# Rebalancing the setup phase across Vector, Scalar, GpSimd and Tensor engines, and interleaving the block transposes with the u-projection

A Trainium2 kernel in raw Bass, reviewed for correctness before it was run.

## The reference

~~~python
import math
import jax, jax.numpy as jnp
from jax import lax
import numpy as np
D_MODEL = 1024
BATCH = 1
SEQ = 2048
DEPTH = 1
CHUNK = 64
MIX_WIDTH = D_MODEL
SSM_WIDTH = MIX_WIDTH // 2
POOL_WIDTH = MIX_WIDTH - SSM_WIDTH
SSM_GROUP = 16
SSM_GROUPS = SSM_WIDTH // SSM_GROUP
SSM_STATE = 64
POOL_WINDOWS = (2, 4, 8, 16)
POOL_GROUPS = len(POOL_WINDOWS)
POOL_GROUP_WIDTH = POOL_WIDTH // POOL_GROUPS
D_FF = ((8 * D_MODEL // 3 + 255) // 256) * 256
CONV_WIDTH = 3
N_MOD = 6
EPS = 1e-6
DT_MIN = 1e-3
DT_MAX = 1e-1
kernel_name = "hymba_s5_pool_convffn_block"
def rms_norm(x, g):
    xf = x.astype(jnp.float32)
    y = xf * lax.rsqrt(jnp.mean(xf * xf, axis=-1, keepdims=True) + EPS)
    return (y * g.astype(jnp.float32)).astype(x.dtype)
def modulate(h, shift, scale):
    return h * (1 + scale[:, None, :]) + shift[:, None, :]
def s5_mixer(u, lam_re, lam_im, log_dt, b_re, b_im, c_re, c_im, d_skip):
    f32 = jnp.float32
    bsz, seq, _ = u.shape
    n_chunks = seq // CHUNK
    lam = lax.complex(lam_re.astype(f32), lam_im.astype(f32))
    dt = jnp.exp(log_dt.astype(f32))[:, None]
    lam_bar = jnp.exp(lam * dt)
    b_mat = lax.complex(b_re.astype(f32), b_im.astype(f32))
    b_bar = ((lam_bar - 1) / lam)[..., None] * b_mat
    c_mat = lax.complex(c_re.astype(f32), c_im.astype(f32))
    d = d_skip.astype(f32).reshape(SSM_GROUPS, SSM_GROUP)
    u_chunks = u.astype(f32).reshape(bsz, n_chunks, CHUNK, SSM_GROUPS, SSM_GROUP)
    u_chunks = u_chunks.transpose(1, 0, 2, 3, 4)
    def combine(e1, e2):
        a1, b1 = e1
        a2, b2 = e2
        return a1 * a2, a2 * b1 + b2
    def chunk_step(state, u_c):
        bu = jnp.einsum('bcgh,gph->bcgp', u_c.astype(jnp.complex64), b_bar)
        bu = bu.at[:, 0].add(lam_bar * state)
        a = jnp.broadcast_to(lam_bar, bu.shape)
        _, xs = lax.associative_scan(combine, (a, bu), axis=1)
        y = jnp.einsum('bcgp,ghp->bcgh', xs, c_mat).real + d * u_c
        return xs[:, -1], y
    state0 = jnp.zeros((bsz, SSM_GROUPS, SSM_STATE), jnp.complex64)
    _, ys = lax.scan(chunk_step, state0, u_chunks)
    return ys.transpose(1, 0, 2, 3, 4).reshape(bsz, seq, SSM_WIDTH)
def multiscale_pool(p, w_pool, b_pool, pool_scale):
    f32 = jnp.float32
    bsz, seq, _ = p.shape
    pf = p.astype(f32)
    cs = jnp.concatenate([jnp.zeros((bsz, 1, POOL_WIDTH), f32), jnp.cumsum(pf, axis=1)], axis=1)
    pos = jnp.arange(1, seq + 1, dtype=f32)[None, :, None]
    pooled = []
    for gi, w in enumerate(POOL_WINDOWS):
        sl = slice(gi * POOL_GROUP_WIDTH, (gi + 1) * POOL_GROUP_WIDTH)
        cs_g = cs[:, :, sl]
        lagged = jnp.concatenate(
            [jnp.zeros((bsz, w - 1, POOL_GROUP_WIDTH), f32), cs_g[:, :seq + 1 - w]], axis=1)
        mean = (cs_g[:, 1:] - lagged) / jnp.minimum(pos, float(w))
        pooled.append(mean - pf[:, :, sl])
    z = jnp.stack(pooled, axis=2)
    z = jnp.einsum('blgc,gcd->blgd', z, w_pool) + b_pool
    return z.reshape(bsz, seq, POOL_WIDTH) * pool_scale
def causal_dwconv(h, w, b):
    ch = h.shape[-1]
    y = lax.conv_general_dilated(
        h, w[:, None, :].astype(h.dtype), window_strides=(1,),
        padding=[(CONV_WIDTH - 1, 0)], dimension_numbers=('NWC', 'WIO', 'NWC'),
        feature_group_count=ch)
    return y + b
def hybrid_layer(x, c, w_ada, b_ada, g_norm_mix, w_in, ssm_lam_re, ssm_lam_im, ssm_log_dt,
                 ssm_b_re, ssm_b_im, ssm_c_re, ssm_c_im, ssm_d, w_glu, b_glu, w_pool, b_pool,
                 pool_scale, w_out, g_norm_ffn, w_up, w_conv, b_conv, w_down):
    mod = jax.nn.silu(c) @ w_ada + b_ada
    sh1, sc1, gt1, sh2, sc2, gt2 = jnp.split(mod, N_MOD, axis=-1)
    h = modulate(rms_norm(x, g_norm_mix), sh1, sc1)
    z_in = h @ w_in
    u, p = z_in[..., :SSM_WIDTH], z_in[..., SSM_WIDTH:]
    y = jax.nn.gelu(s5_mixer(u, ssm_lam_re, ssm_lam_im, ssm_log_dt, ssm_b_re, ssm_b_im,
                             ssm_c_re, ssm_c_im, ssm_d))
    val, gate = jnp.split(y @ w_glu + b_glu, 2, axis=-1)
    y_ssm = val * jax.nn.sigmoid(gate)
    y_pool = multiscale_pool(p, w_pool, b_pool, pool_scale)
    mixed = jnp.concatenate([y_ssm, y_pool], axis=-1) @ w_out
    x = x + gt1[:, None, :] * mixed
    h = modulate(rms_norm(x, g_norm_ffn), sh2, sc2)
    v, g = jnp.split(h @ w_up, 2, axis=-1)
    g = causal_dwconv(g, w_conv, b_conv)
    x = x + gt2[:, None, :] * ((jax.nn.silu(g) * v) @ w_down)
    return x
def setup_inputs(seed: int = 0) -> dict:
    key = jax.random.key(seed)
    ks = jax.random.split(key, 32)
    def nrm(k, shape, scale):
        return jax.random.normal(k, shape, jnp.float32) * scale
    L = DEPTH
    G, P, H = SSM_GROUPS, SSM_STATE, SSM_GROUP
    n_idx = jnp.arange(P, dtype=jnp.float32)
    return {
        "x": nrm(ks[0], (BATCH, SEQ, D_MODEL), 1.0),
        "c": nrm(ks[1], (BATCH, D_MODEL), 1.0),
        "w_ada": nrm(ks[2], (L, D_MODEL, N_MOD * D_MODEL), D_MODEL ** -0.5),
        "b_ada": nrm(ks[3], (L, N_MOD * D_MODEL), 0.02),
        "g_norm_mix": 1.0 + nrm(ks[4], (L, D_MODEL), 0.02),
        "w_in": nrm(ks[5], (L, D_MODEL, MIX_WIDTH), D_MODEL ** -0.5),
        "ssm_lam_re": -0.5 + nrm(ks[6], (L, G, P), 0.01),
        "ssm_lam_im": math.pi * n_idx + nrm(ks[7], (L, G, P), 0.01),
        "ssm_log_dt": jax.random.uniform(ks[8], (L, G), jnp.float32,
                                         math.log(DT_MIN), math.log(DT_MAX)),
        "ssm_b_re": nrm(ks[9], (L, G, P, H), (2 * H) ** -0.5),
        "ssm_b_im": nrm(ks[10], (L, G, P, H), (2 * H) ** -0.5),
        "ssm_c_re": nrm(ks[11], (L, G, H, P), (2 * P) ** -0.5 * 4.0),
        "ssm_c_im": nrm(ks[12], (L, G, H, P), (2 * P) ** -0.5 * 4.0),
        "ssm_d": nrm(ks[13], (L, SSM_WIDTH), 1.0),
        "w_glu": nrm(ks[14], (L, SSM_WIDTH, 2 * SSM_WIDTH), SSM_WIDTH ** -0.5),
        "b_glu": nrm(ks[15], (L, 2 * SSM_WIDTH), 0.02),
        "w_pool": nrm(ks[16], (L, POOL_GROUPS, POOL_GROUP_WIDTH, POOL_GROUP_WIDTH),
                      POOL_GROUP_WIDTH ** -0.5),
        "b_pool": nrm(ks[17], (L, POOL_GROUPS, POOL_GROUP_WIDTH), 0.02),
        "pool_scale": 1.0 + nrm(ks[18], (L, POOL_WIDTH), 0.1),
        "w_out": nrm(ks[19], (L, MIX_WIDTH, D_MODEL), MIX_WIDTH ** -0.5),
        "g_norm_ffn": 1.0 + nrm(ks[20], (L, D_MODEL), 0.02),
        "w_up": nrm(ks[21], (L, D_MODEL, 2 * D_FF), D_MODEL ** -0.5),
        "w_conv": nrm(ks[22], (L, CONV_WIDTH, D_FF), CONV_WIDTH ** -0.5),
        "b_conv": nrm(ks[23], (L, D_FF), 0.02),
        "w_down": nrm(ks[24], (L, D_FF, D_MODEL), D_FF ** -0.5),
        "g_norm_final": 1.0 + nrm(ks[25], (D_MODEL,), 0.02),
    }
def reference(x, c, w_ada, b_ada, g_norm_mix, w_in, ssm_lam_re, ssm_lam_im, ssm_log_dt,
              ssm_b_re, ssm_b_im, ssm_c_re, ssm_c_im, ssm_d, w_glu, b_glu, w_pool, b_pool,
              pool_scale, w_out, g_norm_ffn, w_up, w_conv, b_conv, w_down, g_norm_final):
    for l in range(DEPTH):
        x = hybrid_layer(x, c, w_ada[l], b_ada[l], g_norm_mix[l], w_in[l], ssm_lam_re[l],
                         ssm_lam_im[l], ssm_log_dt[l], ssm_b_re[l], ssm_b_im[l], ssm_c_re[l],
                         ssm_c_im[l], ssm_d[l], w_glu[l], b_glu[l], w_pool[l], b_pool[l],
                         pool_scale[l], w_out[l], g_norm_ffn[l], w_up[l], w_conv[l],
                         b_conv[l], w_down[l])
    return rms_norm(x, g_norm_final)
_drawn_inputs = setup_inputs
def setup_inputs(seed=0):
    import zlib
    import numpy as np
    out = dict(_drawn_inputs(seed))
    spreads = {}
    factors = {'g_norm_mix': 6.071,
     'ssm_lam_re': 8.0,
     'b_glu': 8.0,
     'b_pool': 7.339,
     'g_norm_ffn': 4.52,
     'b_conv': 7.508,
     'g_norm_final': 2.798}
    for name, (base, spread) in spreads.items():
        noise = np.random.default_rng([zlib.crc32(name.encode()), seed]).standard_normal(out[name].shape)
        drawn = base * np.exp(spread * noise) if base else spread * noise
        out[name] = __import__('jax').numpy.asarray(drawn.astype(out[name].dtype))
    for name, factor in factors.items():
        out[name] = (out[name] * factor).astype(out[name].dtype)
    return out
~~~

## The kernel before

This version passed the check below.

Parts that the change does not touch are left out, as marked.

~~~python
import math
from contextlib import ExitStack
import numpy as np
import concourse.bass as bass
from concourse import mybir
F32 = mybir.dt.float32
F32R = mybir.dt.float32r
BF16 = mybir.dt.bfloat16
I32 = mybir.dt.int32
ALU = mybir.AluOpType
ACT = mybir.ActivationFunctionType
P = 128
D = 1024
SEQ = 2048
KD = D // P
SSM_W = 512
POOL_W = 512
G, H, NS = 32, 16, 64
CH = 8
HALF = SEQ // 2
NCH = HALF // CH
QG = 4
NQ = G // QG
WINDOWS = (2, 4, 8, 16)
HALO = 16
D_FF = 2816
NF = D_FF // P
TM = 256
TA = 256
TF = 1024
NP = SEQ // TF
EPS = 1e-6
MULT = [1, 2, 3, 4, 5, 6, 7, 8, 16, 32, 64, 128, 256, 512]
NM = len(MULT)
TWO_PI_PARTS = (6.28125, 0.0019350051879882812, 3.0198272e-07)
LN2_PARTS = (0.693359375, -2.12194440e-4)
ROUND = 12582912.0
# ... lines 38 to 50 left out
class Place:
    def __init__(self, nc, base):
        self.nc, self.base = nc, base
    def at(self, name, kib, shape, dtype=F32):
        size = int(np.prod(shape[1:])) * (2 if dtype == BF16 else 4)
        assert kib * 1024 + size <= SBUF_BYTES, name
        return self.nc.alloc_sbuf_tensor_at(name, list(shape), dtype, offset=self.base + int(kib * 1024))
SBUF_BYTES = 212000
# ... lines 59 to 62 left out
def prepare(nc, S, I):
# ... lines 64 to 66 left out
    ctx = ExitStack()
    kern = m.at("kern", 3, [H, G, P])
    zpad = m.at("zpad", 19, [H, G, 112])
    b_in = [m.at(f"b_in{i}", 59.25 + 2 * i, [P, G, H]) for i in range(2)]
    c_rows = m.at("c_rows", 63.25, [P, 2, 4, 2 * NS])
    c_t = m.at("c_t", 67.25, [P, 2, G, H])
    t5 = [m.at(f"t5_{i}", 71.25 + 2 * i, [P, G, H]) for i in range(2)]
# ... lines 74 to 77 left out
    y8 = m.at("y8", 80.75, [P, 8, G])
    gcol = m.at("norm_g", 81.75, [P, KD])
    csb = m.at("c_in", 82, [P, KD])
    d_t = m.at("d_t", 82.75, [H, G])
    sn, cs = S.sn, S.cs
# ... lines 83 to 90 left out
    lc = m.at("lc", 99, [P, 8, G])
    ls = m.at("ls", 100, [P, 8, G])
    wre = m.at("wre", 101, [P, 8, G])
    wim = m.at("wim", 102, [P, 8, G])
    sm = [m.at(f"sm{i}", 103 + 0.25 * i, [P, G]) for i in range(8)]
    tw = [m.at(f"tw{i}", 105 + 1.0 * i, [P, 8, G]) for i in range(2)]
    ekern = m.at("ekern", 107, [H, G, H])
    t5p = [m.at(f"t5p_{i}", 109 + 2 * i, [P, G, H]) for i in range(2)]
    isb = m.at("isb", 119, [P, G, P])
    cl = m.at("cl", 135, [P, G, 9, H])
    wt = [m.at(f"ada_w{i}", 153 + 4 * i, [P, D]) for i in range(4)]
    brow = m.at("ada_brow", 169, [1, 2048])
    arow = m.at("ada_row", 177, [1, 2048])
    it = m.at("it", 185, [P, G, CH, H])
    csl = S.csl
    ld_c, ld_small, ld_w, ld_g = sem("p_ld_c"), sem("p_ld_small"), [sem(f"p_ld_w{i}") for i in range(4)], sem("p_ld_g")
    c_ready, w_used = sem("p_c_ready"), sem("p_w_used")
    id_ready, lamt, ct_ready, ang_ready, sin_ready = sem("p_id"), sem("p_lamt"), sem("p_ct"), sem("p_ang"), sem("p_sin")
    ct_copied, it_ready, itt, it_copied = sem("p_ctc"), sem("p_it"), sem("p_itt"), sem("p_itc")
    kr, kr_copied, kr_done, cl_ready = sem("p_kr"), sem("p_krc"), sem("p_krd"), sem("p_cl")
    row_out, col_mm, zp_ready, xy_ready = (sem("p_" + n) for n in ("row", "colmm", "zp", "xy"))
    ld_b, ld_lam = sem("p_ldb"), sem("p_ldlam")
    it_ready_d = sem("p_itd")
    w_ada = I["w_ada"][0].rearrange("(p k) n -> p k n", k=KD)
    SP_TOK = 3
    junk = m.at("p_junk", 113, [P, D], BF16)
    block = ctx.enter_context(nc.Block())
    @block.sync
    def _(sp):
        sp.dma_start(csb[:], I["c"][0].rearrange("(p k) -> p k", k=KD)).then_inc(ld_c, 16)
        sp.dma_start(brow[:], I["b_ada"][0:1, 0:2048]).then_inc(ld_b, 16)
        for n in range(2 * KD):
            k, v = divmod(n, 2)
            if n >= 4:
                sp.wait_ge(w_used, n - 3)
            sp.dma_start(wt[n % 4][:], w_ada[:, k, v * D:(v + 1) * D]).then_inc(ld_w[n % 4], 16)
        for b in range(2):
            sp.dma_start(S.xb[b][:], S.x_v[b]).then_inc(S.ld_x[b], 16)
        for k in range(2):
            sp.dma_start(S.wraw[k][:], S.w_in[:, k, :]).then_inc(S.ld_w[k], 16)
    @block.scalar
    def _(act):
        d = act.dma_start
        for i, name in enumerate(("ssm_lam_re", "ssm_lam_im")):
            for dup in range(2):
                d(lam_rows[:, i, dup * NS:(dup + 1) * NS], I[name][0]).then_inc(ld_lam, 16)
        d(dt[:], I["ssm_log_dt"][0:1, :].to_broadcast([P, G])).then_inc(ld_lam, 16)
        for i, name in enumerate(("ssm_b_re", "ssm_b_im")):
            for dup in range(2):
                d(b_in[i][dup * NS:(dup + 1) * NS], I[name][0].rearrange("g p h -> p g h")).then_inc(ld_small, 16)
        for i, name in enumerate(("ssm_c_re", "ssm_c_im")):
            for dup in range(2):
                d(c_rows[:, i, :, dup * NS:(dup + 1) * NS],
                  I[name][0].rearrange("(a g) h p -> (g h) a p", a=4)).then_inc(ld_small, 16)
        d(d_t[:], I["ssm_d"][0].rearrange("(g h) -> h g", h=H), allow_slow_non_contiguous=True).then_inc(ld_small, 16)
        d(gcol[:], I["g_norm_mix"][0].rearrange("(p k) -> p k", k=KD)).then_inc(ld_g, 16)
        d(S.g_ffn[:], I["g_norm_ffn"][0].rearrange("(p k) -> p k", k=KD)).then_inc(ld_g, 16)
        act.wait_ge(ld_c, 16)
        nc.scalar.activation(csl[:], csb[:], ACT.Silu).then_inc(c_ready, 1)
        act.wait_ge(ang_ready, 1)
        nc.scalar.activation(sn[:], ang[:], ACT.Sin).then_inc(sin_ready, 1)
        nc.scalar.activation(cs[:], ang[:], ACT.Sin, scale=0.5).then_inc(sin_ready, 1)
        for i in range(2):
            act.wait_ge(ct_ready, 4 * (i + 1))
            nc.scalar.copy(c_t[:, i].rearrange("p g h -> p (g h)"), ps[1 + i][:]).then_inc(ct_copied, 1)
        act.wait_ge(zp_ready, 1)
        d(S.kpad[:, :, 0:112].rearrange("g h n -> h g n"), zpad[:]).then_inc(S.kpad_st, 16)
        act.wait_ge(w_used, 2 * KD)
        for i in range(4):
            last = nc.scalar.copy(arow[0:1, i * 512:(i + 1) * 512], ps[4 + i][0:1, :])
        last.then_inc(row_out, 1)
        squares(nc, S, act, 0, junk)
        for q in range(NQ):
            act.wait_ge(itt, 4 * (q + 1))
            nc.scalar.copy(isb[:, 4 * q:4 * q + 4, :].rearrange("p g n -> p (g n)"), ps[q % 2][:]).then_inc(it_copied, 1)
        act.wait_ge(it_copied, NQ)
        d(S.mats[:, 0, :], isb[:].rearrange("p g n -> p (g n)")).then_inc(S.mats_st, 16)
        act.wait_ge(cl_ready, 9)
        d(S.mats[:, 1, :].rearrange("p (g n) -> p g n", g=G), cl[:, :, 1:9, :].rearrange("p g t h -> p g (t h)")).then_inc(S.mats_st, 16)
        for q in range(NQ):
            act.wait_ge(kr, 4 * (q + 1))
            nc.scalar.copy(kern[:, 4 * q:4 * q + 4, :].rearrange("p g n -> p (g n)"), ps[2 + q % 2][0:H, :]).then_inc(kr_copied, 1)
        act.wait_ge(kr_done, 1)
        d(S.kpad[:, :, 112:240].rearrange("g h n -> h g n"), kern[:]).then_inc(S.kpad_st, 16)
    @block.gpsimd
    def _(pool):
        ch = S.chain_g.on(pool)
        nc.gpsimd.memset(S.ones[:], 1.0).then_inc(id_ready, 1)
        nc.gpsimd.memset(zpad[:], 0.0).then_inc(zp_ready, 1)
        ch.link(nc.gpsimd.memset(S.ident[:], 0.0))
        ch.link(nc.gpsimd.memset(S.swap[:], 0.0))
        nc.gpsimd.affine_select(out=S.ident[:], in_=S.ident[:], compare_op=ALU.not_equal, fill=1.0, base=0,
                                pattern=[[-1, P]], channel_multiplier=1).then_inc(id_ready, 1)
        ch.link(nc.gpsimd.affine_select(out=S.swap[:], in_=S.swap[:], compare_op=ALU.not_equal, fill=1.0, base=-NS,
                                        pattern=[[-1, P]], channel_multiplier=1))
        nc.gpsimd.affine_select(out=S.swap[:], in_=S.swap[:], compare_op=ALU.not_equal, fill=-1.0, base=NS,
                                pattern=[[-1, P]], channel_multiplier=1).then_inc(id_ready, 1)
        TT = nc.gpsimd.tensor_tensor
        pool.wait_ge(ld_small, 16 * 9)
        pool.wait_ge(xy_ready, 1)
        for s in range(SP_TOK, CH):
            k = CH - 1 - s
            ch.link(TT(t5p[0][:], b_in[0][:], x8[:, k, :].unsqueeze(2).to_broadcast([P, G, H]), ALU.mult))
            ch.link(TT(t5p[1][:], b_in[1][:], y8[:, k, :].unsqueeze(2).to_broadcast([P, G, H]), ALU.mult))
            ch.done(TT(it[:, :, s, :], t5p[0][:], t5p[1][:], ALU.add), it_ready, s - SP_TOK + 1)
    @block.vector
    def _(dve):
        ch = S.chain_v.on(dve)
        L = ch.link
        V = nc.vector
        TT, TS, STT = V.tensor_tensor, V.tensor_scalar, V.scalar_tensor_tensor
        def expf(out, x, n):
# ... lines 203 to 213 left out
            L(STT(out, p, 1.0, exi[:, 0:n].bitcast(F32), ALU.add, ALU.mult))
        dve.wait_ge(ld_lam, 16 * 5)
        dve.wait_ge(lamt, 2)
        L(V.tensor_copy(lam[:].rearrange("p i g -> p (i g)"), ps[0][:, 0:2 * G]))
# ... lines 218 to 269 left out
        TS(y9[im, 1:9], lc[im], -1.0, None, ALU.mult)
        V.memset(x9[re, 0], 1.0)
        V.memset(x9[im, 0], 0.0)
        V.memset(y9[re, 0], 0.0)
        L(V.memset(y9[im, 0], -1.0))
        dve.wait_ge(ld_small, 16 * 9)
        dve.wait_ge(ct_copied, 2)
        for tau in range(9):
            L(TT(t5[0][:], c_t[:, 0], x9[:, tau, :].unsqueeze(2).to_broadcast([P, G, H]), ALU.mult))
            L(TT(t5[1][:], c_t[:, 1], y9[:, tau, :].unsqueeze(2).to_broadcast([P, G, H]), ALU.mult))
            ch.done(TT(cl[:, :, tau, :], t5[0][:], t5[1][:], ALU.add), cl_ready, tau + 1)
        for s in range(SP_TOK):
            k = CH - 1 - s
            L(TT(t5[0][:], b_in[0][:], x8[:, k, :].unsqueeze(2).to_broadcast([P, G, H]), ALU.mult))
            L(TT(t5[1][:], b_in[1][:], y8[:, k, :].unsqueeze(2).to_broadcast([P, G, H]), ALU.mult))
            ch.done(TT(it[:, :, s, :], t5[0][:], t5[1][:], ALU.add), it_ready_d, s + 1)
        dve.wait_ge(ld_g, 32)
        dve.wait_ge(col_mm, 1)
        V.tensor_copy(S.b1[:], ps[4][:, 0:KD])
        STT(S.a1[:], ps[4][:, KD:2 * KD], 1.0, gcol[:], ALU.add, ALU.mult)
        normalise(nc, S, dve, L, 0)
        dve.wait_ge(kr_copied, NQ)
        L(TT(ekern[:], S.ident[0:H, 0:H].unsqueeze(1).to_broadcast([H, G, H]),
             d_t[:].unsqueeze(2).to_broadcast([H, G, H]), ALU.mult))
        TT(kern[:, :, 0:H], kern[:, :, 0:H], ekern[:], ALU.add).then_inc(kr_done, 1)
    @block.tensor
    def _(pe):
        T = nc.tensor
        pe.wait_ge(id_ready, 3)
        pe.wait_ge(ld_lam, 16 * 5)
        for i in range(2):
            T.transpose(ps[0][:, i * G:(i + 1) * G], lam_rows[:, i, :], S.ident[0:G, 0:G]).then_inc(lamt, 1)
        pe.wait_ge(ld_small, 16 * 9)
        for i in range(2):
            for a in range(4):
                T.transpose(ps[1 + i][:, a * P:(a + 1) * P], c_rows[:, i, a, :], S.ident[:]).then_inc(ct_ready, 1)
        pe.wait_ge(c_ready, 1)
        pe.wait_ge(ld_b, 16)
        for i in range(4):
            T.matmul(ps[4 + i][0:1, :], S.ones[0:1, 0:1], brow[0:1, i * 512:(i + 1) * 512], start=True, stop=False)
        for n in range(2 * KD):
            k, v = divmod(n, 2)
            pe.wait_ge(ld_w[n % 4], 16 * (n // 4 + 1))
            for r in range(2):
                last = T.matmul(ps[4 + 2 * v + r][0:1, :], csl[:, k:k + 1], wt[n % 4][:, r * 512:(r + 1) * 512], start=False, stop=k == KD - 1)
            last.then_inc(w_used, 1)
        pe.wait_ge(row_out, 1)
        for k in range(2 * KD):
            last = T.matmul(ps[4][:, k:k + 1], arow[0:1, bass.ds(k // KD * D + k % KD, P, step=KD)], S.ones[0:1, 0:1], start=True, stop=True)
        last.then_inc(col_mm, 1)
        pe.wait_ge(ct_copied, 2)
        pe.wait_ge(it_ready, CH - SP_TOK)
        pe.wait_ge(it_ready_d, SP_TOK)
        for q in range(NQ):
            if q >= 2:
                pe.wait_ge(it_copied, q - 1)
            for g in range(4 * q, 4 * q + 4):
                T.transpose(ps[q % 2][:, (g % 4) * P:(g % 4 + 1) * P], it[:, g].rearrange("p s h -> p (s h)"),
                            S.ident[:]).then_inc(itt, 1)
        pe.wait_ge(cl_ready, 9)
        for q in range(NQ):
            if q >= 2:
                pe.wait_ge(kr_copied, q - 1)
            for g in range(4 * q, 4 * q + 4):
                T.matmul(ps[2 + q % 2][0:H, (g % 4) * P:(g % 4 + 1) * P], it[:, g, CH - 1, :],
                         cl[:, g, 0:8, :].rearrange("p t h -> p (t h)"), start=True, stop=True).then_inc(kr, 1)
    ctx.close()
def rstd_steps(nc, link, out, ss, tmp, half_root):
    V = nc.vector
    m, r = tmp
    link(V.tensor_scalar(m, ss, 1.0 / D, EPS, ALU.mult, ALU.add))
    link(V.reciprocal(r, m))
    half_root(out, r)
    link(V.tensor_tensor(r, out, out, ALU.mult))
    link(V.tensor_tensor(r, r, m, ALU.mult))
    link(V.tensor_scalar(r, r, -0.5, 1.5, ALU.mult, ALU.add))
    link(V.tensor_tensor(out, out, r, ALU.mult))
def squares(nc, S, act, b, junk):
    NJ = TA // P
    act.wait_ge(S.ld_x[b % 2], 16 * (b // 2 + 1))
    if b:
        act.wait_ge(S.xn, NJ * b)
    for j in range(NJ):
        nc.scalar.activation(junk[:], S.xb[b % 2][:, j], ACT.Square, accum_out=S.st[:, 0, j:j + 1]).then_inc(S.sq, 1)
        act.wait_ge(S.sq, NJ * b + j + 1)
    act.wait_ge(S.root_in, b + 1)
    nc.scalar.activation(S.st[:, 1], S.st[:, 3], ACT.Sqrt).then_inc(S.root, 1)
def normalise(nc, S, dve, link, b):
    NJ = TA // P
    dve.wait_ge(S.sq, NJ * (b + 1))
    def half_root(out, r):
        nc.vector.tensor_copy(S.st[:, 3], r).then_inc(S.root_in, 1)
        dve.wait_ge(S.root, b + 1)
    rstd_steps(nc, link, S.st[:, 1], S.st[:, 0], (S.st[:, 2], S.st[:, 4]), half_root)
    for j in range(NJ):
        nc.vector.tensor_scalar(S.xb[b % 2][:, j], S.xb[b % 2][:, j], S.st[:, 1, j:j + 1], None, ALU.mult).then_inc(S.xn, 1)
def project(nc, S, I):
    m, ps, sem = S.map, S.ps, S.sem
    ctx = ExitStack()
    NJ = TA // P
    NBA = SEQ // TA
    xb, ld_x, ld_w, xn = S.xb, S.ld_x, S.ld_w, S.xn
    NR = 6
    wraw = S.wraw + [m.at(f"a_wraw{2 + i}", o, [P, D]) for i, o in enumerate((67.25, 71.25, 199, 203))]
# ... lines 374 to 379 left out
    ET = 32
# ... lines 381 to 383 left out
    ld_w = ld_w + [sem(f"a_ld_w{i}") for i in range(2, NR)]
    tr, fu, lo, mm_u, mm_p, ev_u, ev_p = (sem("a_" + n) for n in ("tr", "full", "lo", "mmu", "mmp", "ev_u", "ev_p"))
    u_st = [sem("a_ust0"), sem("a_ust1")]
    block = ctx.enter_context(nc.Block())
    @block.sync
    def _(sp):
        for k in range(2, KD):
# ... lines 391 to 394 left out
            sp.dma_start(wraw[k % NR][:], S.w_in[:, k, :]).then_inc(ld_w[k % NR], 16)
        for b in range(NBA):
            if b + 2 < NBA:
                sp.wait_ge(tr, KD * (b + 1))
                sp.dma_start(xb[b % 2][:], S.x_v[b + 2]).then_inc(ld_x[b % 2], 16)
            for j in range(NJ):
                n = NJ * b + j
                sp.wait_ge(ev_u, n + 1)
                sp.dma_start(S.u[n * P:(n + 1) * P, :], usb[n % 2][:]).then_inc(u_st[n % 2], 16)
        for i in range(2):
            sp.wait_ge(u_st[i], 16 * NBA * NJ // 2)
    @block.scalar
    def _(act):
# ... lines 408 to 410 left out
        def high(b, k):
            n = KD * b + k
            act.wait_ge(tr, n + 1)
            if n >= 2:
                act.wait_ge(lo, n - 1)
            nc.scalar.activation(full[k % 2][:], ps[k % 2][:, 0:TA], ACT.Identity, bias=S.b1[:, k:k + 1],
                                 scale=S.a1[:, k:k + 1]).then_inc(fu, 1)
        def evac(b):
            for j in range(NJ):
                n = NJ * b + j
                act.wait_ge(mm_u, n + 1)
                if n >= 2:
# ... lines 423 to 427 left out
        squares(nc, S, act, 1, junk)
        for b in range(NBA):
            if b + 1 < NBA:
                for k in range(KD):
                    high(b + 1, k)
            evac(b)
            if b + 2 < NBA:
                squares(nc, S, act, b + 2, junk)
    @block.gpsimd
    def _(pool):
        ch = S.chain_g.on(pool)
        L = ch.link
        Q = nc.gpsimd
        TT = Q.tensor_tensor
# ... lines 442 to 463 left out
    def _(dve):
        V = nc.vector
        ch = S.chain_v.on(dve)
        def low(b, k):
            n = KD * b + k
            dve.wait_ge(fu, n + 1)
            if b >= 2:
                dve.wait_ge(mm_p, 4 * (b - 1))
# ... lines 472 to 476 left out
        def evac(b):
            for j in range(4):
                dve.wait_ge(mm_p, 4 * b + j + 1)
                V.tensor_copy(S.pt[:, j, HALO + b * TA:HALO + (b + 1) * TA], ps[4 + j][:, 0:TA]).then_inc(ev_p, 1)
        for k in range(KD):
            wlow(k)
            low(0, k)
        normalise(nc, S, dve, ch.link, 1)
        dve.wait_ge(S.kpad_st, 32)
        V.memset(S.pt[:, :, 0:HALO], 0.0)
        dve.wait_ge(wlo_p, KD)
        for b in range(NBA):
            if b + 1 < NBA:
                for k in range(KD):
                    low(b + 1, k)
            if b + 2 < NBA:
                normalise(nc, S, dve, ch.link, b + 2)
            evac(b)
    @block.tensor
    def _(pe):
        T = nc.tensor
        def transposes(b):
            pe.wait_ge(xn, NJ * (b + 1))
            for k in range(KD):
                n = KD * b + k
                if n >= 2:
                    pe.wait_ge(fu, n - 1)
                for j in range(NJ):
                    last = T.transpose(ps[k % 2][:, j * P:(j + 1) * P], xb[b % 2][:, j, bass.ds(k, P, step=KD)], S.ident[:])
                last.then_inc(tr, 1)
        def output_u(b, j):
            if b:
                pe.wait_ge(ev_u, NJ * (b - 1) + j + 1)
            js = slice(j * P, (j + 1) * P)
            for k in range(KD):
                if j == 0:
                    pe.wait_ge(lo, KD * b + k + 1)
                    if b == 0:
                        pe.wait_ge(wlo_u, k + 1)
                last = three(nc, ps[2 + j][:], hh[b % 2][:, k, js], hl[b % 2][:, k, js], wh[:, k, 0:SSM_W],
                             wl[:, k, 0:SSM_W], k == 0, k == KD - 1)
            last.then_inc(mm_u, 1)
        def output_p(b, j):
            if b:
                pe.wait_ge(ev_p, 4 * (b - 1) + j + 1)
            elif j == 0:
                pe.wait_ge(wlo_p, KD)
            cs = slice(SSM_W + j * P, SSM_W + (j + 1) * P)
            for k in range(KD):
                last = three(nc, ps[4 + j][:, 0:TA], wh[:, k, cs], wl[:, k, cs], hh[b % 2][:, k, :], hl[b % 2][:, k, :],
                             k == 0, k == KD - 1)
            last.then_inc(mm_p, 1)
        transposes(0)
        for b in range(NBA):
            output_u(b, 0)
            if b + 1 < NBA:
                transposes(b + 1)
            output_u(b, 1)
            for j in range(4):
                output_p(b, j)
    ctx.close()
def scan(nc, S, I):
    m, ps, sem = S.map, S.ps, S.sem
    ctx = ExitStack()
    NQ2 = 2 * NQ
    W = QG * NCH
    tm = m.at("s_t", 71, [P, G, P])
    im = m.at("s_i", 87, [P, G, P])
    om = m.at("s_o", 103, [P, G, P])
    ec, es = S.ec, S.es
    us = m.at("s_u", 151, [P, CH, SSM_W])
    yh = [m.at(f"s_y{i}", 167 + 4 * i, [P, CH, P]) for i in range(2)]
    ut = [m.at(f"s_ut{i}", 175 + 2 * i, [P, W]) for i in range(4)]
    ss = m.at("s_s", 183, [P, W])
    bb = m.at("s_b", 185, [P, QG, NCH])
    zz = [m.at(f"s_z{i}", 187 + 2 * i, [P, QG, NCH]) for i in range(2)]
    xx = [m.at(f"s_x{i}", 191 + 2.0625 * i, [P, QG, NCH + 1]) for i in range(2)]
    uq = m.at("s_uq", 195.125, [P, QG, CH, H])
    pl = [m.at(f"s_pl{i}", 197.125 + 4.0625 * i, [P, HALO + HALF]) for i in range(2)]
# ... lines 556 to 559 left out
    UH = SSM_W // 2
# ... lines 561 to 568 left out
    def _(sp):
# ... lines 570 to 586 left out
        for c in range(2):
            sp.wait_ge(u_q, (c + 1) * NQ // 2)
            load_u(1, c)
    def turns(flip, swap, swap_back, enter, leave, back):
        def do(step, i):
            if 0 <= i < NQ2:
                step(i)
        for i in range(-2, NQ2 + 2):
            do(flip, i + 2)
# ... lines 596 to 601 left out
    def _(pe):
        T = nc.tensor
        def flip(i):
# ... lines 605 to 607 left out
            for g in range(QG):
                last = T.transpose(ps[0][:, g * P:(g + 1) * P], uq[:, g].rearrange("p t h -> p (t h)"), S.ident[:])
            last.then_inc(tr_u, 1)
        def enter(i):
            if i in (0, NQ // 2):
                pe.wait_ge(ld_i[i // (NQ // 2)], 16)
            pe.wait_ge(ut_c, i + 1)
            if i:
                pe.wait_ge(m_used, i)
            for g in range(QG):
                last = T.matmul(ps[1][:, g * P:(g + 1) * P], im[:, i % NQ * QG + g, :], ut[i % 4][:, g * P:(g + 1) * P],
                                start=True, stop=True)
            last.then_inc(s_mm, 1)
# ... lines 621 to 630 left out
        def leave(i):
            if i in (0, NQ // 2):
                pe.wait_ge(ld_m[i // (NQ // 2)], 16 * (CH + 1))
            pe.wait_ge(x_ready, i + 1)
            if i >= 2:
                pe.wait_ge(y_act, i - 1)
            for g in range(QG):
                gg = i % NQ * QG + g
                o = ps[4 + i % 2][:, g * P:(g + 1) * P]
                T.matmul(o, ut[i % 4][:, g * P:(g + 1) * P], tm[:, gg, :], start=True, stop=False)
                last = T.matmul(o, xx[i % 2][:, g, 0:NCH], om[:, gg, :], start=False, stop=True)
            last.then_inc(y_mm, 1)
        def back(i):
# ... lines 644 to 646 left out
            for r in range(2):
                if i > 1:
                    pe.wait_ge(y_c, i - 1 + r - 1)
                for t in range(4):
                    last = T.transpose(ps[6 + r][:, t * P:(t + 1) * P], yh[(i // 2) % 2][:, 4 * r + t, :], S.ident[:])
                last.then_inc(y_tr, 1)
        turns(flip, swap, swap_back, enter, leave, back)
    @block.scalar
    def _(act):
        def gather(i):
            half, q = divmod(i, NQ)
            if q % (NQ // 2) == 0:
                act.wait_ge(ld_u[q // (NQ // 2)], 16 * (half + 1))
            if i:
                act.wait_ge(tr_u, i)
# ... lines 662 to 685 left out
        def back(i):
            if i % 2 == 0:
                return
            half, q = divmod(i, NQ)
            for r in range(2):
                act.wait_ge(y_tr, i - 1 + r + 1)
# ... lines 692 to 696 left out
    def _(dve):
        V = nc.vector
        ch = S.chain_v.on(dve)
        L = ch.link
        TT = V.tensor_tensor
        f = "p g n -> p (g n)"
        def trig(i):
            gs = slice(i % NQ * QG, (i % NQ + 1) * QG)
            return gs, ec[:, gs, :].rearrange(f), es[:, gs, :].rearrange(f)
        def scan_item(i):
# ... lines 707 to 716 left out
            for g in range(QG):
                gg = i % NQ * QG + g
                last = V.tensor_tensor_scan(zz[i % 2][:, g, :], S.rad8[:, gg:gg + 1].to_broadcast([P, NCH]),
                                            zz[i % 2][:, g, :], carry[:, gg:gg + 1], ALU.mult, ALU.add)
            last.then_inc(z_ready, 1)
        def turn_on(i):
# ... lines 723 to 732 left out
            V.tensor_copy(carry[:, gs].unsqueeze(2), x[:, :, NCH:NCH + 1]).then_inc(x_ready, 1)
            if i + 1 == NQ:
                dve.wait_ge(x_ready, NQ)
        L(V.memset(carry[:], 0.0))
        dve.wait_ge(count, 4)
# ... lines 738 to 740 left out
    def _(pool):
        ch = S.chain_g.on(pool)
        L = ch.link
        Q = nc.gpsimd
# ... lines 745 to 765 left out
def mix(nc, S, I):
    m, ps, sem = S.map, S.ps, S.sem
    KG = SSM_W // P
    KM = KD
    NBM = SEQ // TM
# ... lines 771 to 782 left out
    VECS = (3, 4, 2, 5)
    NT = KD + 1
    SV = 4 * NBM // len(VECS)
    SU = SV - 2
    NW = KG + KM
    ld_g, ld_wp = [sem(f"m_ld{i}") for i in range(4)], sem("m_ldwp")
    whi, wlo, wlo_d, yhi, ylo, mm, sg, ys, pmm, pev = (
        sem("m_" + n) for n in ("whi", "wlo", "wlod", "yhi", "ylo", "mm", "sg", "ys", "pmm", "pev"))
# ... lines 791 to 794 left out
    def raw_of(n):
        return n if n < KG else n % 2
    def raw_landed(n):
        return ld_g[raw_of(n)], 16 * (1 if n < KG else 2 + (n - KG) // 2)
    def weight_of(n):
        return (gh, gl, n) if n < KG else (S.oh, S.ol, n - KG)
    def tiles(slot):
        v, i = divmod(slot, SV)
# ... lines 803 to 807 left out
    def _(sp):
# ... lines 809 to 811 left out
        def load_w(n):
            if n >= KG:
                used = n - KG + 1 if n < KG + 2 else n - 1
                sp.wait_ge(whi, used)
                sp.wait_ge(wlo, used)
                sp.wait_ge(wlo_d, min(used, KG))
            sp.dma_start(raw[raw_of(n)][:], wg[:, n] if n < KG else wo[:, n - KG]).then_inc(ld_g[raw_of(n)], 16)
        def load_a(n):
            v, k = divmod(n, NT)
# ... lines 821 to 823 left out
            if k < KD:
                sp.dma_start(wt[n % 2][:], w_ada[:, k, c]).then_inc(ld_a[n % 2], 16)
            else:
                sp.dma_start(wt[n % 2][0:1, :], I["b_ada"][0:1, c]).then_inc(ld_a[n % 2], 16)
        for n in range(KG):
# ... lines 829 to 876 left out
    def _(pool):
        for n in range(NW):
            h, l, k = weight_of(n)
            c = slice(512 if n < KG else 0, D)
            pool.wait_ge(whi, n + 1)
            nc.gpsimd.tensor_tensor(l[:, k, c], raw[raw_of(n)][:, c], h[:, k, c].bitcast(F32), ALU.subtract).then_inc(wlo, 1)
    @block.vector
    def _(dve):
        V = nc.vector
# ... lines 886 to 891 left out
        def ada_tile(n):
            v, k = divmod(n, NT)
            dve.wait_ge(ld_a[n % 2], 16 * (n // 2 + 1))
            if k == 0:
                if v == 3:
                    dve.wait_ge(g_st, 16)
                ins = V.tensor_scalar(ada[:], wt[n % 2][:], S.csl[:, 0:1], None, ALU.mult)
            elif k < KD:
                ins = V.scalar_tensor_tensor(ada[:], wt[n % 2][:], S.csl[:, k:k + 1], ada[:], ALU.mult, ALU.add)
            else:
                ins = V.tensor_tensor(ada[0:1, :], ada[0:1, :], wt[n % 2][0:1, :], ALU.add)
            ins.then_inc(a_used, 1)
            dve.wait_ge(a_used, n + 1)
        def ada_out(v):
# ... lines 906 to 908 left out
            elif v == 1:
                last = V.scalar_tensor_tensor(S.a2[:], ps[6][:, 0:KD], 1.0, S.g_ffn[:], ALU.add, ALU.mult)
            else:
                V.tensor_copy(ada[0:1, 0:512], ps[6][0:1, :])
                last = V.tensor_copy(ada[0:1, 512:D], ps[7][0:1, :])
# ... lines 914 to 918 left out
        for b in range(NBM):
# ... lines 920 to 922 left out
            for t in range(4):
# ... lines 924 to 928 left out
                V.scalar_tensor_tensor(S.yt[:, t, bs], ps[2 * (i % 2)][:, 0:TM], col[:, t:t + 1], sig[i % 2][:], ALU.add,
                                       ALU.mult).then_inc(ys, 1)
                if i and i % SV == 0:
                    ada_out(i // SV - 1)
                for n in tiles(i):
# ... lines 934 to 936 left out
    def _(pe):
        T = nc.tensor
# ... lines 939 to 976 left out
def ffn(nc, S, I):
    m, ps, sem = S.map, S.ps, S.sem
    ctx = ExitStack()
    NT = TF // P
    NO = 2 * NT
    NM = SEQ // P
    KM = KD
# ... lines 984 to 1029 left out
    V, A, T, Q = nc.vector, nc.scalar, nc.tensor, nc.gpsimd
    KP = 6
# ... lines 1032 to 1067 left out
    def _(sp):
        for i in range(3):
            sp.dma_start(crow[i * NF:(i + 1) * NF, :], I["w_conv"][0, i].rearrange("(j p) -> j p", p=P)).then_inc(ld_cw, 16)
        sp.dma_start(crow[3 * NF:4 * NF, :], I["b_conv"][0].rearrange("(j p) -> j p", p=P)).then_inc(ld_cw, 16)
        sp.dma_start(gb[:], S.gates[0:1, :].to_broadcast([P, D])).then_inc(ld_b, 16)
        def load_x(n):
            if n >= 2:
# ... lines 1075 to 1081 left out
        def unit(i, src):
            sp.dma_start(slot[i][:] if len(src.shape) == 2 else slot[i][:].rearrange("p (k n) -> p k n", k=KD), src).then_inc(ld_s[i], 16)
        def load_u(pas, j, freed, between=None):
            for part in (1, 0):
# ... lines 1086 to 1115 left out
        for pas in range(NP):
# ... lines 1117 to 1131 left out
            if pas == 0:
# ... lines 1133 to 1136 left out
                sp.wait_ge(h_st, 16 * NM)
                sp.dma_start(gt[:], S.gates[1:2, :].to_broadcast([P, D])).then_inc(ld_g, 16)
                sp.dma_start(gf[:], I["g_norm_final"].rearrange("(a d) -> a d", a=1).to_broadcast([P, D])).then_inc(ld_g, 16)
            with sp.Fori(0, NF // 2 - 1) as it:
                load_u(pas, 2 * it + 2, freed_of(pas, 2 * it + 2))
# ... lines 1142 to 1145 left out
    def _(act):
# ... lines 1147 to 1156 left out
        def transposed(n):
            act.wait_ge(tr, n + 1)
            if n:
                act.wait_ge(h_st, 16 * n)
# ... lines 1161 to 1175 left out
        def hidden(pas, j, b, guard):
            J = pas * NF + j
# ... lines 1178 to 1183 left out
            for t in range(2):
                act.wait_ge(cvd, 2 * J + t + 1)
                A.activation(cv[t][:], cv[t][:], ACT.Silu, bias=cj[b][:, 3:4]).then_inc(sil, 1)
            for t in range(2):
                act.wait_ge(prod, 2 * J + t + 1)
# ... lines 1189 to 1244 left out
    def _(pool):
# ... lines 1246 to 1251 left out
        def up_low(pas, j, b):
            for part in (1, 0):
                pool.wait_ge(uhi, 2 * (pas * NF + j) + (1 if part else 2))
                Q.tensor_tensor(ul[b][:, part].rearrange("p k n -> p (k n)"), slot[1 - part][:],
                                uh[b][:, part].rearrange("p k n -> p (k n)").bitcast(F32), ALU.subtract).then_inc(ulo, 1)
# ... lines 1257 to 1264 left out
        for pas in range(NP):
# ... lines 1266 to 1269 left out
            if pas == 1:
                pool.wait_ge(ld_g, 32)
            if pas:
                tail(pas - 1, 0)
# ... lines 1274 to 1286 left out
    def _(dve):
# ... lines 1288 to 1290 left out
        V.memset(halo[:], 0.0)
        dve.wait_ge(ld_b, 16)
        def residual(n):
            dve.wait_ge(ld_x[n % 2], 16 * (n // 2 + 1))
# ... lines 1295 to 1301 left out
        def normalise(n):
# ... lines 1303 to 1308 left out
            if n:
                dve.wait_ge(tr, n)
            V.tensor_scalar(xn[:], xt[n % 2][:], c[1], None, ALU.mult).then_inc(xnr, 1)
        def transposed(n):
            dve.wait_ge(tr, n + 1)
            if n:
                dve.wait_ge(h_st, 16 * n)
# ... lines 1316 to 1337 left out
        def conv(pas, j, b):
            J = pas * NF + j
            V.tensor_copy(cj[b][:].unsqueeze(2), cw[:, :, bass.ds(j, 1)])
            V.tensor_copy(gs[:, 0:2], halo[:, bass.ds(j, 1), :]).then_inc(chn, 1)
            dve.wait_ge(chn, 5 * J + 1)
            for t in range(2):
# ... lines 1344 to 1349 left out
                V.scalar_tensor_tensor(cv[t][:], gs[:, o + 2:o + 514], cj[b][:, 2:3], cv[t][:], ALU.mult, ALU.add).then_inc(cvd, 1)
            V.tensor_copy(halo[:, bass.ds(j, 1), :], gs[:, TF:TF + 2]).then_inc(hal, 1)
        def gate(pas, j, b):
            J = pas * NF + j
# ... lines 1354 to 1364 left out
        def tail_residual(pas, g):
            for t in range(4 * g, 4 * g + 4, 2):
                if t == 0 and pas == 0:
                    dve.wait_ge(ld_g, 32)
                ch.link(V.tensor_tensor(acc[:, t], acc[:, t], gt[:], ALU.mult))
                V.tensor_tensor(acc[:, t], acc[:, t], residual_of(dve, pas, t), ALU.add).then_inc(t1[0], 1)
# ... lines 1371 to 1406 left out
    def _(pe):
# ... lines 1408 to 1417 left out
        def flip(n):
# ... lines 1419 to 1422 left out
            for k in range(KD):
                last = T.transpose(ps[6 + k // 4][:, k % 4 * P:(k % 4 + 1) * P], xn[:, bass.ds(k, P, step=KD)], S.ident[:])
            last.then_inc(tr, 1)
        for n in range(NM):
            project_out(n)
            if n == 0:
                pe.wait_ge(ld_cw, 64)
                T.transpose(ps[6][:, 0:4 * NF], crow[:], S.ident[0:4 * NF, 0:4 * NF]).then_inc(cwt, 1)
                pe.wait_ge(cw_ok, 1)
            if n:
# ... lines 1433 to 1435 left out
        def up(pas, j, b, first):
            J = pas * NF + j
            for part, out, done, free in ((1, 0, upg, gev), (0, 2, upv, prod)):
                pe.wait_ge(ulo, 2 * J + (1 if part else 2))
                for t in range(2):
                    if not first:
# ... lines 1442 to 1452 left out
        def down(pas, j, b, first):
            J = pas * NF + j
# ... lines 1455 to 1478 left out
def build(nc, I, debug=None):
    S = Shared()
    base = (nc.sbuf_base + 63) // 64 * 64
    slab = nc.alloc_sbuf_tensor("slab", [P, (SBUF_BYTES + 64) // 4], F32)
    S.map = Place(nc, base)
    ctx = ExitStack()
    S.sem = lambda name: ctx.enter_context(nc.semaphore(name))
    S.ps = [nc.alloc_psum_tensor(f"bank{i}", [P, 512], F32) for i in range(8)]
# ... lines 1487 to 1496 left out
    def dram(name, shape):
        if debug is not None and name in debug:
            return debug[name]
        return nc.dram_tensor(name, list(shape), F32).ap()
# ... lines 1501 to 1524 left out
_INS = ["x", "c", "w_ada", "b_ada", "g_norm_mix", "w_in", "ssm_lam_re", "ssm_lam_im", "ssm_log_dt", "ssm_b_re",
        "ssm_b_im", "ssm_c_re", "ssm_c_im", "ssm_d", "w_glu", "b_glu", "w_pool", "b_pool", "pool_scale", "w_out",
        "g_norm_ffn", "w_up", "w_conv", "b_conv", "w_down", "g_norm_final"]
def kernel(**inputs):
# ... lines 1529 to 1534 left out
    for name in _INS:
        a = _np.ascontiguousarray(inputs[name])
        arrays[f"in_{name}"] = a
        handles[name] = nc.dram_tensor(f"in_{name}", a.shape, _mybir.dt.from_np(a.dtype), kind="ExternalInput").ap()
    handles["out"] = nc.dram_tensor("out_0", (1, SEQ, D), _mybir.dt.float32, kind="ExternalOutput").ap()
# ... lines 1540 to 1543 left out
~~~

## The change

The setup phase should finish sooner. The adaptive-norm matmuls start before the C transposes, the small B/C loads queue behind the Silu, and two more token slices of `it` move from Vector to GpSimd. The PSUM evacuations of `isb` and `kern` are split so that Scalar takes even `q` and Vector odd `q`, with a new semaphore `copied_d` for Vector's half. In `project`, each transpose of the next block is issued between the accumulation steps of the last `output_u` tile, so that the Tensor engine works while Scalar drains the transpose banks.

~~~diff
--- before.py
+++ after.py
@@ -108,12 +108,12 @@
     id_ready, lamt, ct_ready, ang_ready, sin_ready = sem("p_id"), sem("p_lamt"), sem("p_ct"), sem("p_ang"), sem("p_sin")
     ct_copied, it_ready, itt, it_copied = sem("p_ctc"), sem("p_it"), sem("p_itt"), sem("p_itc")
     kr, kr_copied, kr_done, cl_ready = sem("p_kr"), sem("p_krc"), sem("p_krd"), sem("p_cl")
     row_out, col_mm, zp_ready, xy_ready = (sem("p_" + n) for n in ("row", "colmm", "zp", "xy"))
-    ld_b, ld_lam = sem("p_ldb"), sem("p_ldlam")
+    ld_b, ld_lam, copied_d = sem("p_ldb"), sem("p_ldlam"), sem("p_copied_d")
     it_ready_d = sem("p_itd")
     w_ada = I["w_ada"][0].rearrange("(p k) n -> p k n", k=KD)
-    SP_TOK = 3
+    SP_TOK = 1
     junk = m.at("p_junk", 113, [P, D], BF16)
     block = ctx.enter_context(nc.Block())
     @block.sync
     def _(sp):
@@ -134,20 +134,20 @@
         for i, name in enumerate(("ssm_lam_re", "ssm_lam_im")):
             for dup in range(2):
                 d(lam_rows[:, i, dup * NS:(dup + 1) * NS], I[name][0]).then_inc(ld_lam, 16)
         d(dt[:], I["ssm_log_dt"][0:1, :].to_broadcast([P, G])).then_inc(ld_lam, 16)
+        d(gcol[:], I["g_norm_mix"][0].rearrange("(p k) -> p k", k=KD)).then_inc(ld_g, 16)
+        d(S.g_ffn[:], I["g_norm_ffn"][0].rearrange("(p k) -> p k", k=KD)).then_inc(ld_g, 16)
+        act.wait_ge(ld_c, 16)
+        nc.scalar.activation(csl[:], csb[:], ACT.Silu).then_inc(c_ready, 1)
         for i, name in enumerate(("ssm_b_re", "ssm_b_im")):
             for dup in range(2):
                 d(b_in[i][dup * NS:(dup + 1) * NS], I[name][0].rearrange("g p h -> p g h")).then_inc(ld_small, 16)
         for i, name in enumerate(("ssm_c_re", "ssm_c_im")):
             for dup in range(2):
                 d(c_rows[:, i, :, dup * NS:(dup + 1) * NS],
                   I[name][0].rearrange("(a g) h p -> (g h) a p", a=4)).then_inc(ld_small, 16)
         d(d_t[:], I["ssm_d"][0].rearrange("(g h) -> h g", h=H), allow_slow_non_contiguous=True).then_inc(ld_small, 16)
-        d(gcol[:], I["g_norm_mix"][0].rearrange("(p k) -> p k", k=KD)).then_inc(ld_g, 16)
-        d(S.g_ffn[:], I["g_norm_ffn"][0].rearrange("(p k) -> p k", k=KD)).then_inc(ld_g, 16)
-        act.wait_ge(ld_c, 16)
-        nc.scalar.activation(csl[:], csb[:], ACT.Silu).then_inc(c_ready, 1)
         act.wait_ge(ang_ready, 1)
         nc.scalar.activation(sn[:], ang[:], ACT.Sin).then_inc(sin_ready, 1)
         nc.scalar.activation(cs[:], ang[:], ACT.Sin, scale=0.5).then_inc(sin_ready, 1)
         for i in range(2):
@@ -159,16 +159,17 @@
         for i in range(4):
             last = nc.scalar.copy(arow[0:1, i * 512:(i + 1) * 512], ps[4 + i][0:1, :])
         last.then_inc(row_out, 1)
         squares(nc, S, act, 0, junk)
-        for q in range(NQ):
+        for q in range(0, NQ, 2):
             act.wait_ge(itt, 4 * (q + 1))
             nc.scalar.copy(isb[:, 4 * q:4 * q + 4, :].rearrange("p g n -> p (g n)"), ps[q % 2][:]).then_inc(it_copied, 1)
-        act.wait_ge(it_copied, NQ)
+        act.wait_ge(it_copied, NQ // 2)
+        act.wait_ge(copied_d, NQ // 2)
         d(S.mats[:, 0, :], isb[:].rearrange("p g n -> p (g n)")).then_inc(S.mats_st, 16)
         act.wait_ge(cl_ready, 9)
         d(S.mats[:, 1, :].rearrange("p (g n) -> p g n", g=G), cl[:, :, 1:9, :].rearrange("p g t h -> p g (t h)")).then_inc(S.mats_st, 16)
-        for q in range(NQ):
+        for q in range(0, NQ, 2):
             act.wait_ge(kr, 4 * (q + 1))
             nc.scalar.copy(kern[:, 4 * q:4 * q + 4, :].rearrange("p g n -> p (g n)"), ps[2 + q % 2][0:H, :]).then_inc(kr_copied, 1)
         act.wait_ge(kr_done, 1)
         d(S.kpad[:, :, 112:240].rearrange("g h n -> h g n"), kern[:]).then_inc(S.kpad_st, 16)
@@ -287,9 +288,16 @@
         dve.wait_ge(col_mm, 1)
         V.tensor_copy(S.b1[:], ps[4][:, 0:KD])
         STT(S.a1[:], ps[4][:, KD:2 * KD], 1.0, gcol[:], ALU.add, ALU.mult)
         normalise(nc, S, dve, L, 0)
-        dve.wait_ge(kr_copied, NQ)
+        for q in range(1, NQ, 2):
+            dve.wait_ge(itt, 4 * (q + 1))
+            V.tensor_copy(isb[:, 4 * q:4 * q + 4, :].rearrange("p g n -> p (g n)"), ps[q % 2][:]).then_inc(copied_d, 1)
+        for q in range(1, NQ, 2):
+            dve.wait_ge(kr, 4 * (q + 1))
+            V.tensor_copy(kern[:, 4 * q:4 * q + 4, :].rearrange("p g n -> p (g n)"), ps[2 + q % 2][0:H, :]).then_inc(copied_d, 1)
+        dve.wait_ge(kr_copied, NQ // 2)
+        dve.wait_ge(copied_d, NQ)
         L(TT(ekern[:], S.ident[0:H, 0:H].unsqueeze(1).to_broadcast([H, G, H]),
              d_t[:].unsqueeze(2).to_broadcast([H, G, H]), ALU.mult))
         TT(kern[:, :, 0:H], kern[:, :, 0:H], ekern[:], ALU.add).then_inc(kr_done, 1)
     @block.tensor
@@ -298,12 +306,8 @@
         pe.wait_ge(id_ready, 3)
         pe.wait_ge(ld_lam, 16 * 5)
         for i in range(2):
             T.transpose(ps[0][:, i * G:(i + 1) * G], lam_rows[:, i, :], S.ident[0:G, 0:G]).then_inc(lamt, 1)
-        pe.wait_ge(ld_small, 16 * 9)
-        for i in range(2):
-            for a in range(4):
-                T.transpose(ps[1 + i][:, a * P:(a + 1) * P], c_rows[:, i, a, :], S.ident[:]).then_inc(ct_ready, 1)
         pe.wait_ge(c_ready, 1)
         pe.wait_ge(ld_b, 16)
         for i in range(4):
             T.matmul(ps[4 + i][0:1, :], S.ones[0:1, 0:1], brow[0:1, i * 512:(i + 1) * 512], start=True, stop=False)
@@ -312,8 +316,13 @@
             pe.wait_ge(ld_w[n % 4], 16 * (n // 4 + 1))
             for r in range(2):
                 last = T.matmul(ps[4 + 2 * v + r][0:1, :], csl[:, k:k + 1], wt[n % 4][:, r * 512:(r + 1) * 512], start=False, stop=k == KD - 1)
             last.then_inc(w_used, 1)
+            if n == KD:
+                pe.wait_ge(ld_small, 16 * 9)
+                for i in range(2):
+                    for a in range(4):
+                        T.transpose(ps[1 + i][:, a * P:(a + 1) * P], c_rows[:, i, a, :], S.ident[:]).then_inc(ct_ready, 1)
         pe.wait_ge(row_out, 1)
         for k in range(2 * KD):
             last = T.matmul(ps[4][:, k:k + 1], arow[0:1, bass.ds(k // KD * D + k % KD, P, step=KD)], S.ones[0:1, 0:1], start=True, stop=True)
         last.then_inc(col_mm, 1)
@@ -321,16 +330,16 @@
         pe.wait_ge(it_ready, CH - SP_TOK)
         pe.wait_ge(it_ready_d, SP_TOK)
         for q in range(NQ):
             if q >= 2:
-                pe.wait_ge(it_copied, q - 1)
+                pe.wait_ge(copied_d if q % 2 else it_copied, q // 2)
             for g in range(4 * q, 4 * q + 4):
                 T.transpose(ps[q % 2][:, (g % 4) * P:(g % 4 + 1) * P], it[:, g].rearrange("p s h -> p (s h)"),
                             S.ident[:]).then_inc(itt, 1)
         pe.wait_ge(cl_ready, 9)
         for q in range(NQ):
             if q >= 2:
-                pe.wait_ge(kr_copied, q - 1)
+                pe.wait_ge(copied_d if q % 2 else kr_copied, q // 2 + (NQ // 2 if q % 2 else 0))
             for g in range(4 * q, 4 * q + 4):
                 T.matmul(ps[2 + q % 2][0:H, (g % 4) * P:(g % 4 + 1) * P], it[:, g, CH - 1, :],
                          cl[:, g, 0:8, :].rearrange("p t h -> p (t h)"), start=True, stop=True).then_inc(kr, 1)
     ctx.close()
@@ -494,22 +503,24 @@
             evac(b)
     @block.tensor
     def _(pe):
         T = nc.tensor
-        def transposes(b):
-            pe.wait_ge(xn, NJ * (b + 1))
-            for k in range(KD):
-                n = KD * b + k
-                if n >= 2:
-                    pe.wait_ge(fu, n - 1)
-                for j in range(NJ):
-                    last = T.transpose(ps[k % 2][:, j * P:(j + 1) * P], xb[b % 2][:, j, bass.ds(k, P, step=KD)], S.ident[:])
-                last.then_inc(tr, 1)
+        def transpose(b, k):
+            n = KD * b + k
+            if k == 0:
+                pe.wait_ge(xn, NJ * (b + 1))
+            if n >= 2:
+                pe.wait_ge(fu, n - 1)
+            for j in range(NJ):
+                last = T.transpose(ps[k % 2][:, j * P:(j + 1) * P], xb[b % 2][:, j, bass.ds(k, P, step=KD)], S.ident[:])
+            last.then_inc(tr, 1)
         def output_u(b, j):
             if b:
                 pe.wait_ge(ev_u, NJ * (b - 1) + j + 1)
             js = slice(j * P, (j + 1) * P)
             for k in range(KD):
+                if j == NJ - 1 and b + 1 < NBA:
+                    transpose(b + 1, k)
                 if j == 0:
                     pe.wait_ge(lo, KD * b + k + 1)
                     if b == 0:
                         pe.wait_ge(wlo_u, k + 1)
@@ -525,14 +536,13 @@
             for k in range(KD):
                 last = three(nc, ps[4 + j][:, 0:TA], wh[:, k, cs], wl[:, k, cs], hh[b % 2][:, k, :], hl[b % 2][:, k, :],
                              k == 0, k == KD - 1)
             last.then_inc(mm_p, 1)
-        transposes(0)
+        for k in range(KD):
+            transpose(0, k)
         for b in range(NBA):
-            output_u(b, 0)
-            if b + 1 < NBA:
-                transposes(b + 1)
-            output_u(b, 1)
+            for j in range(NJ):
+                output_u(b, j)
             for j in range(4):
                 output_p(b, j)
     ctx.close()
 def scan(nc, S, I):
~~~

## The check

The check is the build for the chip, then a run in the instruction-level simulator with its race detector on. The run must end, and the outputs must be finite and agree with the reference within bounds. The ways it can end:

A. it passes
B. a data race: two accesses to the same memory (SBUF, PSUM or DRAM) that nothing orders, a PSUM bank conflict among them
C. a semaphore race: a wait that different increments can meet, or an increment or clear that is not ordered with a wait and can change what the wait sees
D. deadlock or hang: instructions wait on each other for ever, whether the build finds the cycle, the simulator stops, or the run times out
E. NaN or inf turns up in an output or on the way
F. wrong values: finite, but they differ from the reference by more than the check allows
G. a read of memory that was never written or still holds another tile's data, or an access out of bounds
H. the build refuses the kernel: no space, an operand or instruction that the hardware rules do not allow, or a check of the builder such as low-precision accumulation
I. the chip stops the program with an error

## The review, before the run

Numbers used: NQ = 8, CH = 8, KD = 8, NJ = 2, NBA = 8.

**Split evacuation of `isb` (least trusted).** PE writes `ps[q % 2]`. Scalar reads `ps[0]` for q = 0, 2, 4, 6 and Vector reads `ps[1]` for q = 1, 3, 5, 7.
- Reader waits `itt >= 4 * (q + 1)` give 4, 12, 20, 28 on Scalar and 8, 16, 24, 32 on Vector. PE increments four times per q, so each wait covers its whole bank.
- Reuse waits are `copied_d if q % 2 else it_copied, q // 2`. At q = 2 the wait is `it_copied >= 1` (q = 0 copied). At q = 3 it is `copied_d >= 1` (q = 1 copied). At q = 7 it is `copied_d >= 3` (q = 5 copied). All exact.
- The `isb` store waits for `it_copied` 4 and `copied_d` 4, so all eight slices are present.

**Split evacuation of `kern`.** `copied_d` continues from 4.
- PE waits `q // 2 + NQ // 2` for odd q: 5, 6, 7 at q = 3, 5, 7. The Vector copy of q = 1 is the fifth increment, so this is exact.
- Even q waits for `kr_copied` 1, 2, 3.
- Before the in-place add, Vector waits for `kr_copied` 4 and `copied_d` 8. That covers Scalar's slices and its own. `kr_done` then orders the store.
- Only Vector increments `copied_d`, in program order, so no other increment can satisfy a wait early.

**PSUM banks.** The skill's PSUM page says two engines must not touch one bank and quadrant together. Here Scalar uses 0 and 2, Vector 1 and 3, and PE returns to a bank only after its copy.
- `ps[0]` still holds `lam` at first. Vector's copy of it precedes `it_ready_d`, which PE still awaits because SP_TOK is 1, not 0.
- The C data in `ps[1]` and `ps[2]` is covered by `ct_copied >= 2`.

**Deadlock in `prepare`.** The C transposes now follow n = 8 of the weight loop.
- They need `ld_small`, whose DMAs Scalar issues after Silu. Silu waits only for `ld_c`, loaded by sync. The weight loop needs `c_ready`, loads and `w_used`, none of which depends on `ct_copied`.
- Scalar reaches its `isb` copies after `squares(0)`, which needs Vector's `root_in`. Vector raises that in `normalise`, before its own copies. `col_mm` precedes both. No cycle.

**Moved loads and groups.** `ld_g` still totals 32, `ld_small` 144 and `ld_lam` 80. The accumulation groups in `ps[4..7]` stay open across the C transposes, but those write banks 1 and 2. Sync's x and weight prefetch follows `w_used >= 12`, which still implies the C transposes at n = 8 have finished reading `c_rows`.

**SP_TOK = 1.** GpSimd writes s = 1..7, so `it_ready` reaches 7 and PE waits `CH - SP_TOK` = 7. Vector writes s = 0 and `it_ready_d` reaches 1. GpSimd now also reads k = 5 and 6 of `x8` and `y8`. `xy_ready` is set in hidden lines. The tables are whole `[P, 8, G]` tiles, so one release after the last write should cover every k. This point is not closed by visible code.

**Interleaved transposes in `project`.** `transpose(b + 1, k)` writes `ps[0]` or `ps[1]`. The open accumulation group is in `ps[3]`, so its written-bits are untouched.
- The wait `fu >= n - 1` still protects bank reuse. `last` is local to each function, so `tr` and `mm_u` land on the right instructions.
- `ev_u >= 2b` is now awaited before the transposes. It comes from Scalar's `evac(b - 1)`, which needs `mm_u` 2b and older stores only.
- At k = 2 PE waits for `high(b + 1, 0)`. Later `high` calls need Vector's `low(b + 1, ...)`, whose `mm_p >= 4b` was met by `output_p(b - 1)`. No cycle.
- `output_u` with j = 1 has no `lo` wait inside its k loop. `hh[b % 2]` is complete from j = 0.
- `tr >= KD * (b + 1)` still means block b is fully read before `xb` is reloaded.

**Shapes and numerics.** The new copies are fp32, 512 columns, on 128 or 16 partitions starting at 0. Arithmetic is unchanged. One more semaphore is used; the full total is not visible.

Chances: A 92%, B 2%, C 1%, D 2%, E 0.5%, F 1%, G 0.5%, H 0.5%, I 0.5%.

Forecast: A

## The result

The version passed the check.

## Which parts matter

Each of these was run through the same check:

- the change without its part at lines 146 to 166 (from `d(gcol[:], I["g_norm_mix"][0].rearrange("(p k) -> p k", k=KD)).then_in`) of the kernel before: failed with a data race ("RaceCondition: Single-core race (core 0) / WRITE(norm_g_84) without proper synchronization with prior op WRITE(norm_g_84) that updates p_ld_g to 16, but this WRITE only waited on p_ld_g >= 0. Both are SDMA packets (numbered per (queue, engine) ring, over the whole run, in the order their producers registered them): prior is packets on HWDGE queue of Activation (qActDynamicHW) engines 0,1,2,3,4,5,6,7,8,9,10,11,12,13,14,15 (#5 on engine 0); current is packets on HWDGE queue of Activation (qActDynamicHW) engines 0,1,2,3,4,5,6,7,8,9,10,11,12,13,14,15 (#16 on")
- the change without its part at lines 170 to 291 (from `for q in range(NQ):`) of the kernel before: deadlocked ("DeadlockException: Deadlock detected! / simulate(): machine quiescent with 44 timeline(s) still parked — deadlock: /   core 0 I-208: parked on SemWait { wait: SyncWait { sync_type: semaphore, id: 129, ant_name: Some("p_itt"), wait_mode: sem_ge_imm, wait_value: Some(20), wait_reg: None }, receive_overhead_ns: 8 }")

## Why

**Even/odd split of `isb`.** PE fills `ps[q % 2]`. Scalar empties q = 0, 2, 4, 6 and Vector q = 1, 3, 5, 7. Each reader waits `itt >= 4 * (q + 1)`, and PE adds 4 per q, so a reader starts only after its bank is full. PE returns to a bank under `pe.wait_ge(copied_d if q % 2 else it_copied, q // 2)`: 1, 2, 3 for each parity, exactly the copies already due. The store waits for 4 on both semaphores.

The run without lines 170 to 291 shows that the two halves depend on each other. It drops Vector's copies, so nothing increments `copied_d`, while Scalar's even-only `isb` loop and PE's new wait stay.
- In PE's code the q = 3 wait on `copied_d >= 1` stands before the transposes of q = 3 and q = 4. After q = 2, `itt` is 12.
- Scalar passes q = 0 (needs 4) and q = 2 (needs 12). At q = 4 it waits for 20, which only PE's transposes behind that q = 3 wait can supply.
- Vector's kept `dve.wait_ge(kr_copied, NQ)` needs Scalar copies that come later still.

The tool shows `p_itt` parked at `wait_value: Some(20)`, which fits. PE's own park is read from the code; the printed message does not show it.

**`copied_d` reused for `kern`.** It stands at 4 after the `isb` half. PE's odd trips therefore wait for `q // 2 + NQ // 2`: 5, 6, 7 at q = 3, 5, 7. Without the `NQ // 2` the waits would be 1, 2, 3, already met, and PE could overwrite `ps[3]` before Vector read it (not run). Only Vector increments `copied_d`, so no foreign increment can meet a wait early.

**In-place add on `kern`.** It reads slices written by both engines. `dve.wait_ge(kr_copied, NQ // 2)` covers Scalar's. `dve.wait_ge(copied_d, NQ)` covers Vector's own: the Trainium skill's VectorE: DVE Perf Modes page reports stale same-engine reads when neither a semaphore nor another Vector op stands between writer and reader. Here the linked `ekern` product also stands between the last copy and the add, so what this wait adds is not shown. Dropping it was not run.

**Moved loads.** `gcol` and `S.g_ffn` are now loaded only at the early place. The run without lines 146 to 166 keeps the late pair as well. Two DMAs then write `norm_g` with no wait on `ld_g` between them, and the tool stops at "WRITE(norm_g_84) without proper synchronization with prior op WRITE(norm_g_84)". That run also restores Scalar's full `isb` loop, but its message is about the duplicate load only. It does not test the split.

**C transposes inside the weight loop.** They need `ld_small`, issued by Scalar after the Silu, which needs only `ld_c`. Scalar's wait on `w_used` for `2 * KD` comes after its C copies, and PE reaches the C transposes at n = 8 without waiting for those copies. `pe.wait_ge(ct_copied, 2)` still stands before `ps[1]` is refilled.

**Interleaved transposes in `project`.** `transpose(b + 1, k)` writes banks 0 and 1; the open sum is in `ps[3]`. `pe.wait_ge(fu, n - 1)` guards reuse. `ev_u >= 2b`, now awaited before these transposes, comes from Scalar's `evac(b - 1)`, which precedes `high(b + 1, k)`. Vector's `low(b + 1, k)` needs `mm_p >= 4b`, already given by `output_p(b - 1)`.

**Not settled.** No run isolates the interleave, the `SP_TOK` change or the moved C transposes. The place where `xy_ready` is raised lies in lines left out. Of the runs, only the pass of the whole speaks for these.

## On a chip

The pass does not show that the change saves time on a chip, since no timing is shown. It also leaves open the simultaneous reads of `ps[0]`/`ps[1]` and `ps[2]`/`ps[3]` by Scalar and Vector; the Trainium skill's PSUM — Partial Sum Buffer page reports different banks running clean on trn2, so no collision is expected from them.

## The review in hindsight

The forecast was right. The step that decided it was counting `copied_d` through both phases: "PE waits `q // 2 + NQ // 2` for odd q: 5, 6, 7 at q = 3, 5, 7. The Vector copy of q = 1 is the fifth increment, so this is exact." Together with the remark that only Vector increments it, this closes the one semaphore that serves two purposes.

The review's `itt` figures for Scalar, "4, 12, 20, 28", also account for the deadlock in the run without Vector's copies: the parked value is 20.

"`ld_g` still totals 32" was correct and touches what the other run broke. The line tests the count, though; it does not say that the late pair must go because a second write of `norm_g` would be unordered with the first.

The review marked `xy_ready` as not closed by visible code, which is a fair limit. It did not say what `dve.wait_ge(copied_d, NQ)` does for Vector's own slices beyond "its own"; the same-engine hazard is the reason to order them, though the linked `ekern` product also stands between and no run drops this wait.

## What to carry to other kernels

When an evacuation loop is split between two engines, check three things together: each engine's trips, the producer's reuse wait for each parity, and the final consumers' waits. Leaving out one engine's copies while keeping the producer's wait deadlocked the kernel. A semaphore that serves two phases and is not cleared in between needs the first phase's total added to every wait of the second. When a load is moved, confirm that the old copy is gone: two DMAs into one tile on one queue with no wait on the first one's semaphore between them were reported as a race.
